# A change to a kernel

A Trainium2 kernel in raw Bass. Each change is traced through the code before it is run; then its result is given, and at the end why.

## The inputs

From the reference program:

~~~python
D_MODEL = 1024
BATCH = 1
SEQ = 1024
DEPTH = 1
ATT_HEADS = 16
ATT_HEAD_DIM = 64
KV_LATENT = 128
IDX_HEADS = 8
IDX_DIM = 64
TOPK_MAX = 256
Q_BLOCK = 128
REL_BUCKETS = 32
REL_MAX_DIST = 128
SSM_INNER = 2 * D_MODEL
SSM_HEAD_DIM = 64
SSM_HEADS = SSM_INNER // SSM_HEAD_DIM
SSM_GROUPS = 4
SSM_HEADS_PER_GROUP = SSM_HEADS // SSM_GROUPS
SSM_STATE = 128
SSM_CONV = 4
SSM_CHUNK = 128
SSM_XBC = SSM_INNER + 2 * SSM_GROUPS * SSM_STATE
FFN_DIM = 2816
FFN_CONV = 3
EPS = 1e-6
IN_SPLITS = (
    ATT_HEADS * ATT_HEAD_DIM,
    KV_LATENT,
    IDX_HEADS * IDX_DIM,
    IDX_DIM,
    IDX_HEADS,
    SSM_INNER,
    SSM_XBC,
    SSM_HEADS,
    D_MODEL,
    D_MODEL,
)
IN_COLS = sum(IN_SPLITS)
MEM_TOKENS = 256
ROPE_THETA = 10000.0
RMS_EPS = 1e-6
NEG_INF = -1e30
MLA_HEADS = 8
Q_LORA = 256
KV_LORA = 128
MLA_NOPE = 64
MLA_ROPE = 32
MLA_QK = MLA_NOPE + MLA_ROPE
MLA_V = 64
MLA_W = MLA_HEADS * MLA_V
DIFF_HEADS = 4
DIFF_D = 32
DIFF_V = 2 * DIFF_D
MEM_HEADS = 4
def setup_inputs(seed=0):
    out = dict(first_inputs(seed))
    for name, value in second_inputs(seed + 1).items():
        if name != "x":
            out[name + "_2"] = value
    return out
def setup_inputs(seed=0):
    import zlib
    import numpy as np
    out = dict(_drawn_inputs(seed))
    spreads = {}
    factors = {'kv_norm': 5.002,
     'conv_ssm_b': 6.474,
     'conv_ffn_b': 7.479,
     'norm_g_2': 8.0,
     'mla_q_norm_g_2': 8.0,
     'mla_kv_norm_g_2': 8.0,
     'mla_qn_g_2': 8.0,
     'mla_kn_g_2': 8.0,
     'diff_qn_g_2': 8.0,
     'diff_kn_g_2': 8.0,
     'diff_lambda_2': 3.97,
     'diff_subln_g_2': 8.0,
     'mem_norm_g_2': 8.0,
     'mem_qn_g_2': 8.0,
     'mem_kn_g_2': 8.0}
    for name, (base, spread) in spreads.items():
        noise = np.random.default_rng([zlib.crc32(name.encode()), seed]).standard_normal(out[name].shape)
        drawn = base * np.exp(spread * noise) if base else spread * noise
        out[name] = __import__('jax').numpy.asarray(drawn.astype(out[name].dtype))
    for name, factor in factors.items():
        out[name] = (out[name] * factor).astype(out[name].dtype)
    return out
~~~

## The kernel

This version passes the check below. Parts that the changes do not touch are left out, as marked.

~~~python
import math
from contextlib import ExitStack
import numpy as np
import concourse.bass as bass
from concourse import mybir
F32 = mybir.dt.float32
BF16 = mybir.dt.bfloat16
I32 = mybir.dt.int32
F32R = mybir.dt.float32r
ALU = mybir.AluOpType
ACT = mybir.ActivationFunctionType
AX = mybir.AxisListType
P = 128
S = 1024
D = 1024
TT = S // P
KT = D // P
EPS = 1e-6
HEADS, HD = 16, 64
# ... lines 20 to 25 left out
HPG = SSMH // GROUPS
CONV = 4
FFN = 2816
FT = FFN // P
# ... lines 30 to 33 left out
MEMT = 256
MLAH, NOPE, ROPE, MQK = 8, 64, 32, 96
DH, DD = 8, 32
MEMH = 4
LAM0 = 0.8 - 0.6 * math.exp(-0.3 * 0)
THETA = 10000.0
BIG = 1e30
# ... lines 41 to 46 stand in the diff
    large = exact + (np.log(np.maximum(n, 1).astype(np.float32) / exact)
                     / math.log(REL_MAX / exact) * (BUCKETS - exact)).astype(np.int32)
# ... lines 49 to 52 left out
def hybrid_two_blocks(nc, t):
    ctx = ExitStack()
    with ctx:
        def sb(name, shape, dt=F32):
            return ctx.enter_context(nc.sbuf_tensor(name, shape, dt))
        def sem(name):
            return ctx.enter_context(nc.semaphore(name))
        arena_at = -(-nc.sbuf_base // 32) * 32
        arena = sb("arena", [P, 49 * Kf])
        rounded_tiles = {}
        def rounded(off):
            if off not in rounded_tiles:
                rounded_tiles[off] = nc.alloc_sbuf_tensor_at(f"rounded{off}", [P, Kf], F32R,
                                                             offset=arena_at + int(off * Kf) * 4)
            return rounded_tiles[off][:, :]
        def at(off, *shape):
            o, n = int(off * Kf), int(np.prod(shape))
            v = arena[:, o:o + n]
            if len(shape) == 2:
                v = v.rearrange("p (a b) -> p a b", b=shape[1])
            if len(shape) == 3:
                v = v.rearrange("p (a b c) -> p a b c", b=shape[1], c=shape[2])
            return v
# ... lines 76 to 78 left out
        after = scan[:, 1, :]
# ... lines 80 to 97 left out
        r_dqn, r_dkn, r_sub = rows[:, 288:320], rows[:, 320:352], rows[:, 352:416]
# ... lines 99 to 117 left out
        x3_d = dram("x3_d", [P, TT * D])
# ... lines 119 to 124 left out
        tile_of, before = {}, {}
# ... lines 126 to 138 left out
        def completed(name):
            return filled[tile_of[name][0]], tile_of[name][1]
        def empty(name):
            return evacuated[tile_of[name][0]]
        def written(name):
            return evacuated[tile_of[name][0]], tile_of[name][1] + 1
# ... lines 145 to 165 stand in the diff
                                             for f, g, lo, hi, src in pieces], gate))
            if split:
                split_order.append(name)
        def loaded(name):
# ... lines 170 to 182 stand in the diff
        w_in2 = kp(t["w_in_2"][0])
        def w_cols(name, w, k0, kn, lo, n, gate=0, split=False):
            weight(name, [(kn, n, 0, n, w[:, k0:k0 + kn, lo:lo + n])], gate, split)
        def w_wide(name, w, kn, lo, n, gate=0, split=False):
            for k in range(0, kn, 2):
                w_cols((name, k), w, k, 2, lo, n, gate, split)
# ... lines 189 to 195 left out
        for j in range(8):
            w_cols(("q", j), w_in, 0, 8, O_Q + P * j, P, split=True)
        for c in range(4):
            w_wide(("z", c), w_in, 8, O_Z + 512 * c, 512, split=True)
        for g, o in enumerate((O_GS, O_GA)):
# ... lines 201 to 212 stand in the diff
            w_wide(("o", c), w_o, 8, 512 * c, 512, split=True)
        w_up, w_dn = kp(t["w_ffn_up"][0]), kp(t["w_ffn_down"][0])
        for j in range(FT):
            w_cols(("up", j, 0), w_up, 0, 8, P * j, P, split=True)
            w_cols(("up", j, 1), w_up, 0, 8, FFN + P * j, P, split=True)
        w_mem = kp(t["w_mem_kv_2"][0])
        w_wide(("dn", 0), w_dn, FT, 0, 512, split=True)
        w_wide("mem", w_mem, 8, 0, 512)
        w_wide(("dn", 1), w_dn, FT, 512, 512, split=True)
        IN2 = [(0, 416), (416, 512), (928, 512), (1440, 512), (1952, 512)]
        for c, (lo, n) in enumerate(IN2):
# ... lines 224 to 230 stand in the diff
        consts_made = sem("consts_made")
# ... lines 232 to 239 left out
        phase_done = sem("phase_done")
# ... lines 241 to 257 left out
        back_in = [sem(f"back_in{i}") for i in range(6)]
# ... lines 259 to 266 left out
        high_made = sem("high_made")
# ... lines 268 to 277 left out
        sq_ready = sem("sq_ready")
# ... lines 279 to 335 left out
        gate = at(40, S)
# ... lines 337 to 341 left out
        actT = at(16, FT, S)
        act_parts = [[[rounded(off + n) for n in range(2)] for off in offs]
                     for offs in ((12, 14), (8, 38))]
        memx, memT, memkv, kmT = (at(8, 2, D), at(10, KT, MEMT), at(40, 2, 512),
# ... lines 346 to 350 left out
        pA, pB, pZ = at(8, TT, 416), at(24, TT, 1024), at(32, TT, 1024)
# ... lines 352 to 356 left out
        qTm, kTm = at(0, MLAH, S), at(16, MLAH, S)
# ... lines 358 to 360 left out
        htmp = at(48.75, 256)
# ... lines 362 to 368 stand in the diff
        squared_n = {}
# ... lines 370 to 409 left out
        def stat_of(name, k=None):
            col, width = stat_at[name]
            return stat[:, col:col + width] if k is None else stat[:, col + k:col + k + 1]
        def rooted(name):
            return rstd_ready, stat_n[name]
        def bc(ap, n, axis=2):
            shape = list(ap.shape)
            return ap.unsqueeze(axis).broadcast_to(shape[:axis] + [n] + shape[axis:])
# ... lines 418 to 423 left out
        for i in range(TT):
            for h in range(HEADS):
                r, j = 64 * (h % 2), h // 2
                units1.append(unit(
                    "a", i, i + 1, qT[r:r + 64, j, i * P:(i + 1) * P],
                    lambda lo, hi, r=r, j=j: kT[r:r + 64, j, lo:hi],
                    lambda b, h=h: v[:, b, h * 64:h * 64 + 64], h=h,
                    mask=strip[:, (7 - i) * P:S] if i < 2 else negmask[:, score_off[i]:score_off[i] + (i + 1) * P]))
        units2 = []
        for i in range(TT):
            for h in range(MLAH):
                units2.append(unit(
                    "m", i, i + 1, qTm[0:MQK, h, i * P:(i + 1) * P],
                    lambda lo, hi, h=h: kTm[0:MQK, h, lo:hi],
                    lambda b, h=h: vM[:, b, h * 64:h * 64 + 64], h=h, mask=strip[:, (7 - i) * P:S]))
        for i in range(TT):
            for m in range(2 * DH // 2):
                r, j = 32 * (m % 4), m // 4
                units2.append(unit(
                    "d", i, i + 1, pB[r:r + 32, i, j * P:(j + 1) * P],
                    lambda lo, hi, r=r, j=j: pB[r:r + 32, lo // P:hi // P, 256 + j * P:256 + (j + 1) * P],
                    lambda b, m=m: pB[:, b, 512 + 64 * (m // 2):576 + 64 * (m // 2)], h=m,
                    mask=strip[:, (7 - i) * P:S]))
        for i in range(TT):
            for h in range(MEMH):
                r, j = 64 * (h % 2), h // 2
                units2.append(unit(
                    "e", i, 2, pB[r:r + 64, i, 768 + j * P:768 + (j + 1) * P],
                    lambda lo, hi, r=r, j=j: kmT[r:r + 64, j, lo:hi],
                    lambda b, h=h: memkv[:, b, 256 + h * 64:320 + h * 64], h=h, mask=strip[:, 0:256]))
        N1 = len(units1)
# ... lines 455 to 460 left out
        def _(pe):
# ... lines 462 to 466 left out
            def four(name, blocks):
                out = bank(name)
                pe.wait_ge(*vacated(name))
                for n, src in enumerate(blocks):
                    last = tr(out[:, n * P:(n + 1) * P], src)
                last.then_inc(full(name), 1)
# ... lines 473 to 502 left out
            def stationary_parts(name, wnames, xhigh, xlow, key=None, n0=0):
                for wn in wnames:
                    pe.wait_ge(*split(wn))
# ... lines 506 to 544 left out
            def attend(units, base, after_block):
                n = len(units)
                pending = None
                for s in range(n + 4):
                    if s < n:
                        u = units[s]
                        out = bank(("S", base + s), 1 if u["nk"] <= 4 else 2)
                        pe.wait_ge(*vacated(("S", base + s)))
                        pe.wait_ge(*vacated(("S", base + s), -1))
                        for lo, hi in chunks(u["nk"] * P):
                            last = mm(out[:, lo:hi], u["q"], u["k"](lo, hi))
                        last.then_inc(full(("S", base + s)), 1)
                    if pending is not None:
                        after_block(pending)
                        pending = None
                    if 0 <= s - 2 < n:
                        u, g = units[s - 2], base + s - 2
                        probs = rings_of(g)[1][g % 3]
                        pe.wait_ge(exp_ready, g + 1)
                        for grp in range(last_group(u) + 1):
                            out = bank(("T", g, grp))
                            pe.wait_ge(*vacated(("T", g, grp)))
                            for b in range(4 * grp, min(4 * grp + 4, u["nk"])):
                                last = tr(out[:, (b - 4 * grp) * P:(b - 4 * grp + 1) * P], probs[:, b * P:(b + 1) * P])
                            last.then_inc(full(("T", g, grp)), 1)
                    if 0 <= s - 3 < n:
                        u, g = units[s - 3], base + s - 3
                        pT = rings_of(g)[2][g % 3]
                        pe.wait_ge(*written(("T", g, last_group(u))))
                        out = bank(("O", g))
                        pe.wait_ge(*vacated(("O", g)))
                        for b in range(u["nk"]):
                            last = mm(out[:, 0:64], pT[:, b * P:(b + 1) * P], u["v"](b), b == 0, b == u["nk"] - 1)
                        last.then_inc(full(("O", g)), 1)
                        if u["ph"] == "a" and u["h"] == HEADS - 1:
                            pending = u["i"]
# ... lines 581 to 589 left out
            mm(out[0:HEADS, 0:384], relb[0:BUCKETS, :], onehot[0:BUCKETS, :]).then_inc(full("bias"), 1)
# ... lines 591 to 659 left out
            def att_transposed(i):
                pe.wait_ge(*written(("O", HEADS * i + HEADS - 1)))
# ... lines 662 to 684 left out
            def ssd_tail(n):
# ... lines 686 to 690 left out
                for h in range(HPG):
                    lo = (HPG * g + h) * 64
# ... lines 693 to 726 left out
            for half in range(2):
                for j in range(KT):
                    stationary_parts(("so", half, j), [("so", half, j)], yhi, ylo, "y" if j == 0 else None, 8 * half)
# ... lines 730 to 736 stand in the diff
            for tt in range(TT):
# ... lines 738 to 749 stand in the diff
                    for half in range(2):
                        pe.wait_ge(*written(("mx", tt, half)))
                for k in range(0, 8, 2):
                    pe.wait_ge(*loaded(("mem", k)))
                ws = [weight_at(("mem", k), 512) for k in range(0, 8, 2)]
                for tt in range(2):
                    out = bank(("mem", tt))
                    pe.wait_ge(*vacated(("mem", tt)))
                    for k in range(KT):
                        last = mm(out, memT[:, k, tt * P:(tt + 1) * P], ws[k // 2][:, k % 2, :], k == 0, k == KT - 1)
# ... lines 760 to 767 stand in the diff
                    pe.wait_ge(*vacated(("dn", c, tt)))
                for k in range(FT):
                    if k % 2 == 0:
                        pe.wait_ge(*split((("dn", c), k)))
# ... lines 772 to 782 left out
                    else:
                        last.then_inc(dn_spent, 1)
                        if k % 2:
# ... lines 786 to 791 stand in the diff
                    pe.wait_ge(*written(("h3", tt, half)))
            for c, (lo, n) in enumerate(IN2):
                token_rows_parts(("in2", c), n, 8, h3hi, h3lo, "h3" if c == 0 else None)
            pe.wait_ge(heads_ready, 3)
            for x in (0, 1, 2, 3, 6, 7):
# ... lines 797 to 803 stand in the diff
            pe.wait_ge(w_small_in, 32)
# ... lines 805 to 848 left out
        def _(sp):
# ... lines 850 to 852 left out
            for name, m, r0, n in COLS:
                sp.dma_start(row_stage[r0:r0 + n, m, :], row_ap(name)).then_inc(consts_in, 16)
            taps = row_ap("conv_ffn_w")
            sp.dma_start(row_stage[0:88, 2, :], taps[0:88, :]).then_inc(consts_in, 16)
            sp.dma_start(row_stage[0:44, 3, :], taps[88:132, :]).then_inc(consts_in, 16)
            sp.dma_start(onehot[0:BUCKETS, :], t["buckets"]).then_inc(consts_in, 16)
            sp.dma_start(relb[0:BUCKETS, :], t["rel_bias"]).then_inc(consts_in, 16)
            for tt in range(TT):
                sp.dma_start(x_tok[:, tt, :], t["x"][0, tt * P:(tt + 1) * P, :]).then_inc(x_in[tt], 16)
            for name, dst in ROWS:
                src = t[name]
                n = src.shape[-1]
                sp.dma_start(dst, bass.AP(src.tensor, src.offset, [[0, P], [1, n]])).then_inc(rows_in, 16)
            def relative_bias():
                sp.wait_ge(*written("bias"))
                src = bias_row[0:HEADS, :].unsqueeze(1).broadcast_to([HEADS, P, 384])
                sp.dma_start(bias_d, src).then_inc(bias_out, 16)
                sp.wait_ge(bias_out, 16)
                src = bass.AP(bias_d.tensor, P - 1, [[384 - 1, P], [P * 384, HEADS], [1, 256]])
                sp.dma_start(biasT, src).then_inc(bias_in, 16)
            def gate_rows():
                sp.wait_ge(phase_done, 4 * 3)
                for c in range(TT):
                    if c >= 2:
                        sp.wait_ge(gated, c - 1)
                    sp.dma_start(zc[c % 2], z_d[c * P:(c + 1) * P, :]).then_inc(z_in[c % 2], 16)
            def branch_inputs():
                sp.wait_ge(*completed(("so", 0, KT - 1)))
                sp.dma_start(attTd.rearrange("p k s -> p (k s)"), attT_d).then_inc(back_in[1], 16)
            def tokens_again():
                sp.wait_ge(phase_done, 4 * 1)
                sp.dma_start(hT.rearrange("p k s -> p (k s)"), hT_d).then_inc(back_in[0], 16)
            def residual():
                sp.wait_ge(*completed(("ao", KT - 1)))
                sp.dma_start(x1E, t["x"][0].rearrange("(a p) n -> p a n", p=P)).then_inc(x_again, 16)
            def mla_weights():
# ... lines 889 to 907 stand in the diff
            sp.wait_ge(out_done, 16 * TT)
        @block.gpsimd
        def _(pool):
# ... lines 911 to 916 left out
            def split_weights(*names):
                for name in names:
                    n = 416 if name[0] == ("in2", 0) else P
                    raw = weight_at(name, n)
                    high_part, low_part = parts_at(name, n)
                    pool.wait_ge(*loaded(name))
                    pool.tensor_copy(high_part, raw)
                    pool.drain()
                    pool.tensor_tensor(out=low_part, in0=raw, in1=high_part.bitcast(F32),
                                       op=ALU.subtract).then_inc(weights_split, 1)
# ... lines 927 to 954 left out
            for n in range(NG + 5):
# ... lines 956 to 970 left out
                if n >= 5 and (n - 5) % GROUPS == 0:
# ... lines 972 to 976 left out
                    pool.wait_ge(z_in[cc % 2], 16 * (cc // 2 + 1))
# ... lines 978 to 1005 stand in the diff
                if n < TT:
# ... lines 1007 to 1010 left out
            split_weights(*[(("in2", 1), k) for k in range(0, 8, 2)])
            power("cc")
            split_weights(*[(("in2", c), k) for c in (2, 3) for k in range(0, 8, 2)])
            power("dd")
# ... lines 1015 to 1029 stand in the diff
                act.wait_ge(*completed(name))
                src = psum_of(name) if src is None else src
                act.activation(out, src, func, scale=scale).then_inc(empty(name), 1)
# ... lines 1033 to 1038 left out
            def scale_tile(name, key, src, buf, tt, first=False):
                if not first and tt >= 2:
                    act.wait_ge(*completed((key, tt - 2, 1)))
                act.wait_ge(*rooted(name))
# ... lines 1043 to 1096 left out
            for n in range(2 * KT):
# ... lines 1098 to 1101 left out
                act.wait_ge(*written(("gate", g, j)))
# ... lines 1103 to 1116 left out
            def attend(units, base):
                n = len(units)
                for s in range(n + 3):
                    if s < n:
                        u, g = units[s], base + s
                        scores_ring, probs_ring, _ = rings_of(g)
                        act.wait_ge(*written(("S", g)))
                        if s >= 3:
                            act.wait_ge(*completed(("T", g - 3, last_group(units[s - 3]))))
                        w = u["nk"] * P
                        act.activation(probs_ring[g % 3][:, 0:w], scores_ring[g % 2][:, 0:w], ACT.Exp, scale=-1.0,
                                       bias=negmax[:, g % 4:g % 4 + 1],
                                       accum_out=rsum[:, g % 8:g % 8 + 1]).then_inc(exp_ready, 1)
                    if 0 <= s - 3 and units[s - 3]["ph"] == "a" and units[s - 3]["h"] == HEADS - 1:
                        i = units[s - 3]["i"]
                        for half in range(2):
                            copy(attT[:, 4 * half:4 * half + 4, i * P:(i + 1) * P], ("aT", i, half),
                                 psum_of(("aT", i, half)).rearrange("p (a b) -> p a b", b=P))
                        act.wait_ge(*written(("aT", i, 1)))
                        act.dma_start(attT_d.rearrange("p (k s) -> p k s", k=KT)[:, :, i * P:(i + 1) * P],
                                      attT[:, :, i * P:(i + 1) * P]).then_inc(attT_out, 16)
                    if 0 <= s - 1 < n:
                        u, g = units[s - 1], base + s - 1
                        if s - 1 >= 3:
                            act.wait_ge(*completed(("O", g - 3)))
                        pT = rings_of(g)[2][g % 3]
                        for grp in range(last_group(u) + 1):
                            w = min(4, u["nk"] - 4 * grp) * P
                            copy(pT[:, grp * 512:grp * 512 + w], ("T", g, grp), psum_of(("T", g, grp))[:, 0:w])
# ... lines 1146 to 1149 left out
            act.wait_ge(back_in[0], 16)
# ... lines 1151 to 1158 left out
            for n in range(NG + 4):
# ... lines 1160 to 1177 left out
                if n >= 6 and (n - 6) % GROUPS == 0:
                    cc = (n - 6) // GROUPS
                    act.wait_ge(*rooted(("ssd", cc)))
# ... lines 1181 to 1195 left out
            def gate_again(n):
                act.dma_start(gate, gate_d[n // KT, n % KT]).then_inc(gate_in, 16)
# ... lines 1198 to 1202 left out
            for n in range(1, 2 * KT + 1):
# ... lines 1204 to 1206 left out
                if n in (4, 5):
                    act.wait_ge(back_in[1], 16)
                    for k in range(4 * (n - 4), 4 * (n - 4) + 4):
                        high_part(ahi[k], attTd[:, k, :])
# ... lines 1211 to 1217 stand in the diff
                    square_sum(("h2", n), x1E[:, n, :], junkE).then_inc(squared, 1)
                    act.dma_start(x1_d[:, n * D:(n + 1) * D], x1E[:, n, :]).then_inc(x1_out, 16)
                if n >= 1:
# ... lines 1221 to 1227 stand in the diff
                act.wait_ge(*written(("ug", j)))
                g = actT[:, j, :]
# ... lines 1230 to 1233 left out
            act.dma_start(x1.rearrange("p a n -> p (a n)"), x1_d).then_inc(back_in[2], 16)
            for k in range(FT):
# ... lines 1236 to 1238 left out
                if k == 3:
                    act.wait_ge(mem_in, 16)
                    for tt in range(2):
                        square_sum(("mem", tt), memx[:, tt, :], hs3[:, tt, :]).then_inc(squared, 1)
# ... lines 1243 to 1245 left out
                        scale_tile(("mem", tt), "mx", memx[:, tt, :], hs3, tt)
            act.wait_ge(*completed(("dn", 0, TT - 1)))
            nf = t["norm_final"]
            act.dma_start(nfb, bass.AP(nf.tensor, nf.offset, [[0, P], [1, D]])).then_inc(nf_in, 16)
            lv = t["diff_lambda_2"]
# ... lines 1251 to 1265 stand in the diff
                    act.wait_ge(*written(("dn", 1, n)))
                    square_sum(("x3", n), x1[:, n, :], junkG).then_inc(squared, 1)
                if 2 <= n < TT + 2:
                    act.wait_ge(resid, n - 1)
                    act.dma_start(x3_d[:, (n - 2) * D:(n - 1) * D], x1[:, n - 2, :]).then_inc(x3_out, 16)
                    square_sum(("h3", n - 2), x1[:, n - 2, :], junkG).then_inc(squared, 1)
                if n >= 3:
                    if n < 5:
                        act.wait_ge(*completed(("mx", n - 3, 1)))
# ... lines 1275 to 1306 left out
            for tt in range(TT + 1):
# ... lines 1308 to 1327 left out
                for key, dst, scale in (("qTm", qTm, -MQK ** -0.5), ("kTm", kTm, 1.0)):
                    for half in range(2):
                        name = (key, tt - 1, half)
                        copy(dst[0:MQK, 4 * half:4 * half + 4, (tt - 1) * P:tt * P], name,
                             psum_of(name)[0:MQK, :].rearrange("p (a b) -> p a b", b=P), scale=scale)
            end_phase(act)
            act.wait_ge(phase_done, 4 * 9)
# ... lines 1335 to 1340 stand in the diff
                    copy(yT2[:, 4 * half:4 * half + 4, tt * P:(tt + 1) * P], name,
# ... lines 1342 to 1346 left out
        def _(dve):
            def tt_(out, a, b, op):
                return dve.tensor_tensor(out=out, in0=a, in1=b, op=op)
            def stt(out, a, scalar, b, op0, op1):
                return dve.scalar_tensor_tensor(out=out, in0=a, scalar=scalar, in1=b, op0=op0, op1=op1)
            def mean(name, n):
                v = stat_of(name)
                dve.tensor_scalar(v, v, 1.0 / n, EPS, ALU.mult, ALU.add).then_inc(mean_ready, 1)
            def heads(ap, n):
                return ap.rearrange("p (h c) -> p h c", h=n)
            def with_gain(key, dst, m, col, tiles):
                for tt in tiles:
                    for half in range(2):
# ... lines 1360 to 1362 left out
                        tt_(dst[:, 4 * half:4 * half + 4, tt * P:(tt + 1) * P], src, bc(g, P), ALU.mult).then_inc(empty((key, tt, half)), 1)
            def low_part(name, out, src, high_part):
                dve.wait_ge(*high(name))
                return tt_(out, src, high_part.bitcast(F32), ALU.subtract).then_inc(parts_made, 1)
# ... lines 1367 to 1374 left out
            dve.tensor_copy(bias_row[0:HEADS, :], psum_of("bias")[0:HEADS, 0:384]).then_inc(empty("bias"), 1)
# ... lines 1376 to 1388 left out
            dve.wait_ge(*rooted("ckv"))
            tt_(c_lat, c_lat, bc(stat_of("ckv"), LAT), ALU.mult).then_inc(heads_ready, 1)
            n = 0
            for i in range(2, TT):
                nk = (i + 1) * P
                sc = scores[:, score_off[i]:score_off[i] + nk]
                for h in range(IDXH):
# ... lines 1396 to 1399 left out
                    else:
                        stt(sc, rel[:, n % 2, 0:nk], w, sc, ALU.mult, ALU.add).then_inc(relu_used, 1)
# ... lines 1402 to 1449 left out
            for tt in range(TT):
                for half in range(2):
# ... lines 1452 to 1460 stand in the diff
                        dve.wait_ge(*completed(("S", g)))
                        out = psum_of(("S", g))
                        if u["ph"] == "a":
                            lo = max(0, w - 256)
# ... lines 1465 to 1471 left out
                    if s >= 3:
# ... lines 1473 to 1478 left out
                        dve.wait_ge(*completed(("O", g)))
# ... lines 1480 to 1498 left out
                        ins.then_inc(empty(("O", g)), 1)
# ... lines 1500 to 1518 left out
            def ssd_front(c):
                for g in range(GROUPS):
# ... lines 1521 to 1527 left out
                    tt_(heads(xdt[c % 2][:, span], HPG), src, bc(dt[:, c, hs_], 64), ALU.mult).then_inc(empty(("xt", c, g)), 1)
# ... lines 1529 to 1531 left out
            def ssd_mix(n):
# ... lines 1533 to 1541 left out
                tt_(m, m, bc(cbm[c % 2][:, g * P:(g + 1) * P], HPG, 1), ALU.mult).then_inc(mixed, 1)
# ... lines 1543 to 1580 left out
            for j in range(KT):
                m = mergedT[:, j, :]
                dve.wait_ge(*written(("so", 0, j)))
                dve.wait_ge(*completed(("so", 1, j)))
                tt_(m, m, psum_of(("so", 1, j)), ALU.add).then_inc(empty(("so", 1, j)), 1)
                dve.drain()
                dve.wait_ge(gate_in, 16 * (j + 1))
                tt_(m, m, gate, ALU.mult).then_inc(merged_ready, 1)
# ... lines 1589 to 1591 left out
            for j in range(KT + 1):
                if j < KT:
# ... lines 1594 to 1596 left out
                    tt_(gate, gate, psum_of(("ao", j)), ALU.mult).then_inc(empty(("ao", j)), 1)
                    dve.drain()
                    tt_(m, m, gate, ALU.add).then_inc(merged_ready, 1)
# ... lines 1600 to 1606 stand in the diff
                tt_(part, part, psum_of((key, c, tt)), ALU.add).then_inc(empty((key, c, tt)), 1)
            dve.wait_ge(x_again, 16)
            for tt in range(TT):
                add_to(x1E, "o", 0, tt)
            for n in range(TT + 5):
                if n < TT:
                    add_to(x1E, "o", 1, n)
                if 1 <= n <= TT:
                    dve.wait_ge(squared, squared_n[("h2", n - 1)])
                    mean(("h2", n - 1), D)
# ... lines 1617 to 1625 stand in the diff
            for j in range(FT):
                pair = [(actT[:, j, :], ("ug", j), j), (accF[j % 2], ("uv", j), FT + j)]
                for a, name, ch in pair:
# ... lines 1629 to 1634 left out
                    for m in (1, 0):
                        if m == 0:
                            dve.drain()
                        ins = stt(a[:, 2 - m:S], u[:, 0:S - 2 + m], cols[:, 2, 44 * m + ch:44 * m + ch + 1], a[:, 2 - m:S],
                                  ALU.mult, ALU.add)
                    ins.then_inc(empty(name), 1)
# ... lines 1641 to 1647 stand in the diff
                if k == 5:
                    for tt in range(2):
                        dve.wait_ge(squared, squared_n[("mem", tt)])
                        mean(("mem", tt), D)
            dve.wait_ge(back_in[2], 16)
# ... lines 1653 to 1658 stand in the diff
            tt_(sq4, km, km, ALU.mult)
            dve.drain()
            dve.reduce_sum(stat_of("memk"), dsq[:, 0:512].rearrange("p (a c) -> p a c", c=64), axis=AX.X)
            dve.drain()
            mean("memk", 64)
            dve.wait_ge(*rooted("memk"))
            r = stat_of("memk").rearrange("p (a h) -> p a h", a=2)
            for tt in range(2):
                tt_(km[:, tt], km[:, tt], bc(r[:, tt], 64), ALU.mult)
            dve.drain()
# ... lines 1669 to 1675 stand in the diff
                add_to(x1, "dn", 1, tt)
            dve.wait_ge(nf_in, 16)
            for n in range(TT + 2):
# ... lines 1679 to 1681 left out
                if 1 <= n < TT + 1:
                    dve.wait_ge(*rooted(("x3", n - 1)))
# ... lines 1684 to 1734 left out
            dve.wait_ge(*rooted("cc"))
            tt_(pA[:, :, 0:256], pA[:, :, 0:256], bc(cc[:, 0:TT], 256), ALU.mult)
            tt_(pA[:, :, 256:384], pA[:, :, 256:384], bc(cc[:, TT:2 * TT], 128), ALU.mult).then_inc(heads_ready, 1)
# ... lines 1738 to 1755 left out
            dve.wait_ge(*rooted("dd"))
# ... lines 1757 to 1774 left out
            dve.wait_ge(*rooted("mqm"))
# ... lines 1776 to 1779 left out
            for tt in range(TT):
                q = heads(pB[:, tt, 768:1024], 4)
                ins = tt_(q, q, bc(r_mqn, 4, 1), ALU.mult)
# ... lines 1783 to 1789 stand in the diff
                    dve.wait_ge(sq_made, 2 * tt + n + 1)
                    dve.reduce_sum(stat_of((key, tt)), squares, axis=AX.X).then_inc(empty(name), 1)
                    dve.drain()
                    mean((key, tt), MQK)
            head_squares(0)
            for tt in range(TT):
                sides = (("mq", qtok[tt % 2], r_qn), ("mk", ktok[tt % 2], r_kn))
                for key, x, gain in sides:
                    xh = heads(x, MLAH)
                    dve.wait_ge(*rooted((key, tt)))
# ... lines 1800 to 1803 left out
                    rotate(xh[:, :, 64:96].rearrange("p h (a c) -> p h a c", a=2), tt, MLAH, htmp).then_inc(heads_ready, 1)
                    dve.drain()
                if tt < TT - 1:
# ... lines 1807 to 1827 stand in the diff
                low_part(("y2", k), y2lo[k], yT2[:, k, :], y2hi[k])
            dve.wait_ge(back_in[3], 16)
# ... lines 1830 to 1849 left out
~~~

## The check

Each version is built for the chip and then run in the instruction-level simulator with its race detector on. The run must end, and the outputs must be finite and agree with the reference within bounds. A version can fail by a data race, a semaphore race, a deadlock, NaN or inf, wrong values, a read of memory that it has not written, or a refusal by the build. The simulator fills memory that was never written with NaN and refuses most reads of bytes that still belong to an earlier tile. The race detector takes semaphore waits and drains, with what follows from them, as order. Queue order serves between TensorE's matmuls and transposes, except in the row-tile case below; on another engine it does not order a compute instruction's write after an earlier compute instruction's read, whatever the distance. It also counts as data races, when nothing orders them, two engines on one PSUM bank and 32-partition quadrant, reads included; two matmuls from different row tiles of one tiling mode into one bank and quadrant; and two Pool instructions in which different Q7 cores both read or both write the same 16 partitions, the cores being counted from each operand's start partition. A wait on an engine's compute instruction covers its earlier compute instructions. Most reads of SBUF or PSUM bytes last written under another tensor's name are refused, padding included.

## Change 1, to the kernel above

~~~diff
--- before.py
+++ after.py
@@ -41,6 +41,7 @@
 LOW, TAKEN, SPLIT = -3e38, -3.4e38, -3.2e38
 Kf = 1024
 W_SLOTS = 8
+EXTRA_SLOTS = (10, 11, 14, 15)
 def bucket_table():
     n = np.maximum(255 - np.arange(384), 0)
     exact = BUCKETS // 2
@@ -145,21 +146,24 @@
         def vacated(name, k=0):
             b, count = before[name][k]
             return evacuated[b], count + 1
-        wslot_in = [sem(f"wslot_in{i}") for i in range(W_SLOTS)]
+        wslot_in = [sem(f"wslot_in{i}") for i in range(W_SLOTS + len(EXTRA_SLOTS))]
         weights_split = sem("weights_split")
-        weights, slot_count = {}, [0] * W_SLOTS
-        slot_user, next_slot = [None] * W_SLOTS, [0]
+        weights, slot_count = {}, [0] * len(wslot_in)
+        slot_user, next_slot = [None] * len(wslot_in), [0]
         order = []
         split_order = []
         spent_by = {}
-        def weight(name, pieces, gate=0, split=False):
+        def slot_at(i):
+            return 41 + i if i < W_SLOTS else EXTRA_SLOTS[i - W_SLOTS]
+        def weight(name, pieces, gate=0, split=False, extra=None):
             n = 2 if split else 1
             i = next_slot[0]
-            i = (i + i % n) % W_SLOTS
-            next_slot[0] = (i + n) % W_SLOTS
+            i = (i + i % n) % W_SLOTS if extra is None else W_SLOTS + extra
+            if extra is None:
+                next_slot[0] = (i + n) % W_SLOTS
             earlier = [u for u in dict.fromkeys(slot_user[i:i + n]) if u is not None]
             slot_user[i:i + n] = [name] * n
-            base = arena[:, (41 + i) * Kf:(42 + i) * Kf]
+            base = at(slot_at(i), Kf)
             slot_count[i] += 16 * len(pieces)
             weights[name] = (i, slot_count[i])
             order.append((name, i, earlier, [(base[:, 0:f * g].rearrange("p (a b) -> p a b", b=g)[:, :, lo:hi], src)
@@ -170,13 +174,13 @@
             i, count = weights[name]
             return wslot_in[i], count
         def weight_at(name, n):
-            base = arena[:, (41 + weights[name][0]) * Kf:(42 + weights[name][0]) * Kf]
+            base = at(slot_at(weights[name][0]), Kf)
             return base[:, 0:(Kf // n) * n].rearrange("p (a b) -> p a b", b=n)
         def split(name):
             return weights_split, split_order.index(name) + 1
         def parts_at(name, n):
             i = weights[name][0]
-            return [rounded(41 + s)[:, 0:(Kf // n) * n].rearrange("p (a b) -> p a b", b=n) for s in (i + 1, i)]
+            return [rounded(slot_at(s))[:, 0:(Kf // n) * n].rearrange("p (a b) -> p a b", b=n) for s in (i + 1, i)]
         def kp(ap):
             return ap.rearrange("(k p) n -> p k n", p=P)
         w_in = kp(t["w_in"][0])
@@ -201,12 +205,14 @@
             for j in range(KT):
                 w_cols(("gate", g, j), w_in, 0, 8, o + P * j, P, split=True)
         PH_SSM, PH_MERGE, PH_OUT2 = 2, 4, 10
+        LAST_MLA = TT * (HEADS + MLAH) - 1
         for j in range(XT):
             w_cols(("x", j), w_in, 0, 8, O_X + P * j, P, PH_SSM, True)
         w_so, w_ao, w_o = kp(t["w_ssm_out"][0]), kp(t["w_att_out"][0]), kp(t["w_out"][0])
+        next_slot[0] = 6
         for half in range(2):
             for j in range(KT):
-                w_cols(("so", half, j), w_so, 8 * half, 8, P * j, P, PH_MERGE, True)
+                w_cols(("so", half, j), w_so, 8 * half, 8, P * j, P, PH_MERGE if (half, j) != (0, 0) else 3, True)
         for j in range(KT):
             w_cols(("ao", j), w_ao, 0, 8, P * j, P, PH_MERGE, True)
         for c in range(2):
@@ -224,7 +230,10 @@
             w_wide(("in2", c), w_in2, 8, lo, n, split=True)
         w_o2 = kp(t["w_out_2"][0])
         for c in range(2):
-            w_wide(("o2", c), w_o2, 8, 512 * c, 512, PH_OUT2, True)
+            for k in range(0, 8, 2):
+                first = c == 0 and k < 4
+                weight((("o2", c), k), [(2, 512, 0, 512, w_o2[:, k:k + 2, 512 * c:512 * c + 512])],
+                       ("O", LAST_MLA) if first else PH_OUT2, True, k if first else None)
         x_in = [sem(f"x_in{i}") for i in range(TT)]
         consts_in = sem("consts_in")
         rows_in = sem("rows_in")
@@ -362,7 +371,7 @@
         A2 = rings(41, (43, 44, 45), 46)
         od, odsq = at(8, TT, 256), at(12, TT, 256)
         yT2, xo = at(0, KT, S), at(16, TT, D)
-        y2hi, y2lo = [[rounded(off + k) for k in range(KT)] for off in (8, 0)]
+        y2hi, y2lo = [[rounded(off + k) for k in range(KT)] for off in (24, 0)]
         def rings_of(g):
             return A1 if g < N1 else A2
         stat_col, stat_n, stat_at = {}, {}, {}
@@ -730,7 +739,6 @@
             for j in range(KT):
                 stationary_parts(("ao", j), [("ao", j)], ahi, alo, "att" if j == 0 else None)
             end_phase(pe)
-            pe.wait_ge(phase_done, 4 * 5)
             for c in range(2):
                 token_rows_parts(("o", c), 512, 8, mhi, mlo, "m" if c == 0 else None)
             norm_tiles("h2", hsE, TT, range(TT))
@@ -738,12 +746,10 @@
                 for half in range(2):
                     pe.wait_ge(*written(("h2", tt, half)))
             end_phase(pe)
-            pe.wait_ge(phase_done, 4 * 6)
             for j in range(FT):
                 stationary_parts(("ug", j), [("up", j, 0)], h2hi, h2lo, "h2" if j == 0 else None)
                 stationary_parts(("uv", j), [("up", j, 1)], h2hi, h2lo)
             end_phase(pe)
-            pe.wait_ge(phase_done, 4 * 7)
             def memory():
                 norm_tiles("mx", hs3, 2 * TT, range(2))
                 for tt in range(2):
@@ -760,8 +766,6 @@
                     last.then_inc(full(("mem", tt)), 1)
                 for k in range(0, 8, 2):
                     spent_by[("mem", k)] = completed(("mem", 1))
-                pe.wait_ge(sq_ready, 1)
-                four(("kmT",), [memkv[:, n % 2, (n // 2) * P:(n // 2 + 1) * P] for n in range(4)])
             for c in range(2):
                 outs = [bank(("dn", c, tt)) for tt in range(TT)]
                 for tt in range(TT):
@@ -786,6 +790,8 @@
                             spent_by[(("dn", c), k - 1)] = dn_spent, down_step(c, k)
                 if c == 0:
                     memory()
+            pe.wait_ge(sq_ready, 1)
+            four(("kmT",), [memkv[:, n % 2, (n // 2) * P:(n // 2 + 1) * P] for n in range(4)])
             norm_tiles("h3", hs3, 2 * TT + 2, range(TT))
             for tt in range(TT):
                 for half in range(2):
@@ -797,7 +803,6 @@
                 for half in range(2):
                     four(("dT", x, half), [pB[:, 4 * half + n, x * P:(x + 1) * P] for n in range(4)])
             end_phase(pe)
-            pe.wait_ge(phase_done, 4 * 8)
             for k in range(3):
                 for half in range(2):
                     four(("cqT", k, half), [pA[:, 4 * half + n, k * P:(k + 1) * P] for n in range(4)])
@@ -889,19 +894,19 @@
                 sp.wait_ge(phase_done, 4 * 8)
                 sp.dma_start(wuq, kp(t["w_uq_2"][0])).then_inc(w_small_in, 16)
                 sp.dma_start(wukv, t["w_ukv_2"][0]).then_inc(w_small_in, 16)
-            ahead = {"w_uk": relative_bias, ("x", 0): tokens_again, ("so", 0, 0): gate_rows,
+            ahead = {"w_uk": relative_bias, ("x", 0): tokens_again, ("so", 0, 1): gate_rows,
                      ("so", 1, 4): branch_inputs, (("o", 1), 0): residual, (("o2", 0), 0): mla_weights}
             for n, (name, slot, earlier, pieces, gate) in enumerate(order):
                 if name in ahead:
                     ahead[name]()
                 for tile in earlier:
                     sp.wait_ge(*spent_by[tile])
-                if gate:
+                if isinstance(gate, tuple):
+                    sp.wait_ge(*completed(gate))
+                elif gate:
                     sp.wait_ge(phase_done, 4 * gate)
                 for dst, src in pieces:
                     sp.dma_start(dst, src).then_inc(wslot_in[slot], 16)
-                if n == len(order) - 1:
-                    sp.dma_start(xo.rearrange("p a n -> p (a n)"), x3_d).then_inc(back_in[3], 16)
             for tt in range(TT):
                 sp.wait_ge(*written(("o2", 1, tt)))
                 sp.dma_start(t["out"][0, tt * P:(tt + 1) * P, :], xo[:, tt, :]).then_inc(out_done, 16)
@@ -978,28 +983,26 @@
                     pool.tensor_tensor(out=yb[cc % 2], in0=yb[cc % 2], in1=zc[cc % 2], op=ALU.mult).then_inc(gated, 1)
                 if n >= 6 and (n - 6) % GROUPS == 0:
                     power(("ssd", (n - 6) // GROUPS))
+            split_weights(("so", 0, 0))
             end_phase(pool)
             pool.wait_ge(phase_done, 4 * 4)
-            split_weights(*[("so", half, j) for half in range(2) for j in range(KT)])
+            split_weights(*[("so", half, j) for half in range(2) for j in range(KT) if half or j])
             split_weights(*[("ao", j) for j in range(KT)])
             end_phase(pool)
-            pool.wait_ge(phase_done, 4 * 5)
             split_weights(*[(("o", c), k) for c in range(2) for k in range(0, 8, 2)])
             power(*[("h2", i) for i in range(TT)])
             end_phase(pool)
-            pool.wait_ge(phase_done, 4 * 6)
             for j in range(FT):
                 split_weights(("up", j, 0), ("up", j, 1))
             end_phase(pool)
-            pool.wait_ge(phase_done, 4 * 7)
             for k in range(0, FT, 2):
                 split_weights((("dn", 0), k))
                 if k == 8:
                     power(("mem", 0), ("mem", 1))
-            for k in range(0, 8, 2):
+            for k in range(0, 4, 2):
                 split_weights((("dn", 1), k))
             power("memk")
-            for k in range(8, FT, 2):
+            for k in range(4, FT, 2):
                 split_weights((("dn", 1), k))
             split_weights(*[(("in2", 0), k) for k in (0, 2, 4)])
             for n in range(TT + 2):
@@ -1015,15 +1018,16 @@
             split_weights(*[(("in2", 4), k) for k in range(0, 8, 2)])
             power("mqm")
             end_phase(pool)
-            pool.wait_ge(phase_done, 4 * 8)
             for tt in range(TT):
                 power(("mq", tt), ("mk", tt))
             end_phase(pool)
             pool.wait_ge(phase_done, 4 * 9)
+            split_weights(*[(("o2", 0), k) for k in (0, 2)])
             power("sub")
             end_phase(pool)
             pool.wait_ge(phase_done, 4 * 10)
-            split_weights(*[(("o2", c), k) for c in range(2) for k in range(0, 8, 2)])
+            split_weights(*[(("o2", 0), k) for k in (4, 6)])
+            split_weights(*[(("o2", 1), k) for k in range(0, 8, 2)])
         @block.scalar
         def _(act):
             def copy(out, name, src=None, func=ACT.Copy, scale=1.0):
@@ -1211,7 +1215,6 @@
                 if n > KT:
                     high_part(mhi[n - KT - 1], mergedT[:, n - KT - 1, :])
             end_phase(act)
-            act.wait_ge(phase_done, 4 * 5)
             for n in range(TT + 1):
                 if n < TT:
                     act.wait_ge(*written(("o", 1, n)))
@@ -1221,7 +1224,7 @@
                     scale_tile(("h2", n - 1), "h2", x1E[:, n - 1, :], hsE, n - 1)
             act.wait_ge(x1_out, 16 * TT)
             end_phase(act)
-            act.wait_ge(phase_done, 4 * 6)
+            act.wait_ge(*written(("h2", TT - 1, 1)))
             for k in range(KT):
                 high_part(h2hi[k], h2T[:, k, :])
             for j in range(FT):
@@ -1251,15 +1254,16 @@
             act.dma_start(lamv, bass.AP(lv.tensor, lv.offset, [[0, P], [32, 4], [1, 32]])).then_inc(pos_in, 16)
             act.dma_start(pos_i, t["positions_2"][0].rearrange("(a p) -> p a", p=P),
                           allow_slow_non_contiguous=True).then_inc(pos_in, 16)
-            for tt in range(2):
-                copy(memkv[:, tt, :], ("mem", tt))
+            act.wait_ge(*completed(("mx", 1, 1)))
             act.drain()
             for k in range(FT):
                 if k >= 2:
                     act.wait_ge(dn_spent, down_step(1, k - 2))
                 high_part(act_parts[1][k % 2][0], actT[:, k, :])
                 if k == 1:
-                    copy(kmT.rearrange("p a b -> p (a b)"), ("kmT",))
+                    for tt in range(2):
+                        copy(memkv[:, tt, :], ("mem", tt))
+            copy(kmT.rearrange("p a b -> p (a b)"), ("kmT",))
             act.wait_ge(*completed(("dn", 1, TT - 1)))
             for n in range(TT + 3):
                 if n < TT:
@@ -1335,6 +1339,7 @@
             attend(units2, N1)
             end_phase(act)
             act.wait_ge(phase_done, 4 * 10)
+            act.dma_start(xo.rearrange("p a n -> p (a n)"), x3_d).then_inc(back_in[3], 16)
             for tt in range(TT):
                 for half in range(2):
                     name = ("yT2", tt, half)
@@ -1452,9 +1457,11 @@
                     dve.wait_ge(*completed(("v", tt, half)))
                     dve.tensor_copy(v[:, tt, half * 512:half * 512 + 512], psum_of(("v", tt, half))).then_inc(empty(("v", tt, half)), 1)
             dve.wait_ge(bias_in, 16)
-            def attend(units, base):
+            def attend(units, base, between={}):
                 n = len(units)
                 for s in range(n + 3):
+                    if s in between:
+                        between[s]()
                     if s < n:
                         u, g = units[s], base + s
                         w = u["nk"] * P
@@ -1600,7 +1607,6 @@
                 if j >= 1:
                     low_part(("m", j - 1), mlo[j - 1], mergedT[:, j - 1, :], mhi[j - 1])
             end_phase(dve)
-            dve.wait_ge(phase_done, 4 * 5)
             def add_to(x, key, c, tt):
                 part = x[:, tt, c * 512:(c + 1) * 512]
                 dve.wait_ge(*completed((key, c, tt)))
@@ -1617,9 +1623,9 @@
                 if n >= 5:
                     with_gain("h2", h2T, 1, 16, [n - 5])
             end_phase(dve)
-            dve.wait_ge(phase_done, 4 * 6)
             for k in range(KT):
                 low_part(("h2", k), h2lo[k], h2T[:, k, :], h2hi[k])
+            dve.wait_ge(phase_done, 4 * 6)
             def gate_times_value(j):
                 dve.wait_ge(silu_made, j + 1)
                 tt_(actT[:, j, :], actT[:, j, :], accF[j % 2], ALU.mult)
@@ -1641,7 +1647,6 @@
             dve.drain()
             gate_times_value(FT - 1)
             end_phase(dve)
-            dve.wait_ge(phase_done, 4 * 7)
             for k in range(FT):
                 hi, lo = act_parts[0][k % 2]
                 low_part(("act", 0, k), lo, actT[:, k, :], hi)
@@ -1653,6 +1658,9 @@
             for tt in range(TT):
                 add_to(x1, "dn", 0, tt)
             with_gain("mx", memT, 1, 32, range(2))
+            for k in range(2):
+                hi, lo = act_parts[1][k % 2]
+                low_part(("act", 1, k), lo, actT[:, k, :], hi)
             dve.wait_ge(*written(("mem", 1)))
             km = memkv[:, :, 0:256].rearrange("p a (h c) -> p a h c", c=64)
             sq4 = dsq[:, 0:512].rearrange("p (a h c) -> p a h c", a=2, c=64)
@@ -1669,7 +1677,7 @@
             for tt in range(2):
                 ins = tt_(km[:, tt], km[:, tt], bc(r_mkn, 4, 1), ALU.mult)
             ins.then_inc(sq_ready, 1)
-            for k in range(FT):
+            for k in range(2, FT):
                 hi, lo = act_parts[1][k % 2]
                 low_part(("act", 1, k), lo, actT[:, k, :], hi)
             for tt in range(TT):
@@ -1783,7 +1791,6 @@
             ins.then_inc(heads_ready, 1)
             dve.drain()
             end_phase(dve)
-            dve.wait_ge(phase_done, 4 * 8)
             def head_squares(tt):
                 for n, (key, name, w) in enumerate((("mq", ("uq", tt), MQK), ("mk", ("ukv", tt), 128))):
                     squares = psum_of(name)[:, 0:MLAH * w].rearrange("p (h c) -> p h c", c=w)[:, :, 0:MQK]
@@ -1807,21 +1814,28 @@
                     head_squares(tt + 1)
             end_phase(dve)
             dve.wait_ge(phase_done, 4 * 9)
-            attend(units2, N1)
-            dve.drain()
-            tt_(odsq, od, od, ALU.mult)
-            dve.drain()
-            dve.reduce_sum(stat_of("sub"), odsq.rearrange("p a (h c) -> p (a h) c", c=64), axis=AX.X)
-            dve.drain()
-            mean("sub", 64)
-            o3 = od.rearrange("p a (h c) -> p (a h) c", c=64)
-            dve.wait_ge(*rooted("sub"))
-            tt_(o3, o3, bc(stat_of("sub"), 64), ALU.mult)
-            dve.drain()
-            tt_(o3, o3, bc(r_sub, 32, 1), ALU.mult)
-            dve.drain()
-            zd = pZ[:, :, 512:768]
-            stt(zd, od, 1.0 - LAM0, zd, ALU.mult, ALU.mult)
+            def by_head(x, a):
+                return x[:, 2 * a:2 * a + 2, :].rearrange("p a (h c) -> p (a h) c", c=64)
+            def sub_squares(a):
+                dve.drain()
+                tt_(odsq[:, 2 * a:2 * a + 2, :], od[:, 2 * a:2 * a + 2, :], od[:, 2 * a:2 * a + 2, :], ALU.mult)
+                dve.drain()
+                dve.reduce_sum(stat_of("sub")[:, 8 * a:8 * a + 8], by_head(odsq, a), axis=AX.X)
+                if a == TT // 2 - 1:
+                    dve.drain()
+                    mean("sub", 64)
+            def sub_scale(a):
+                o3, zd = by_head(od, a), pZ[:, 2 * a:2 * a + 2, 512:768]
+                dve.wait_ge(*rooted("sub"))
+                tt_(o3, o3, bc(stat_of("sub")[:, 8 * a:8 * a + 8], 64), ALU.mult)
+                dve.drain()
+                tt_(o3, o3, bc(r_sub, 8, 1), ALU.mult)
+                dve.drain()
+                stt(zd, od[:, 2 * a:2 * a + 2, :], 1.0 - LAM0, zd, ALU.mult, ALU.mult)
+            after_diff = TT * (MLAH + DH) + 3
+            between = {after_diff + a: lambda a=a: sub_squares(a) for a in range(TT // 2)}
+            between.update({after_diff + 10 + a: lambda a=a: sub_scale(a) for a in range(TT // 2)})
+            attend(units2, N1, between)
             end_phase(dve)
             dve.wait_ge(phase_done, 4 * 10)
             for k in range(KT):
~~~

### Trace

1. Hunks in order.
- `EXTRA_SLOTS = (10, 11, 14, 15)` adds four arena slots and four semaphores. `slot_at` maps index 0..7 to 41..48 and 8..11 to 10, 11, 14, 15.
- `next_slot[0] = 6` puts `("so",0,0)` in slots 6,7 with gate 3. `("o2",0)` k=0,2 go to the extra slots, gated by `("O", LAST_MLA)`.
- `y2hi` moves from 8..15 to 24..31.
- PE loses phase waits 5, 6, 7 and 8. The `kmT` transposes move behind the second down product.
- SP: `gate_rows` moves to `("so",0,1)`, tuple gates appear, and the `xo` load leaves.
- Pool: waits 5..8 go, `("so",0,0)` and two o2 tiles are split early, and memk moves.
- Act: wait 5 goes, wait 6 becomes `written(("h2",7,1))`, the `memkv` and `kmT` copies move, and the `xo` load arrives.
- DVE: waits 5, 7 and 8 go, wait 6 moves, two low parts move up, and the "sub" work goes inside `attend`.

2. Slot arithmetic. For k=0, extra=0, i=8: raw and low part at arena 10, high part at `rounded(11)`. For k=2, extra=2, i=10: raw at 14, high at 15. `earlier` is empty for both. `next_slot` is not advanced. `(o2,0),4` and later use regular slots with gate 10. Pool's order 0, 2, 4, 6, then c=1 equals `split_order`, so `weights_split` counts match.

3. Is the tuple gate the right unit? N1 is 8*16=128, and the m units are 128..191. `LAST_MLA` = 8*24-1 = 191. `completed` looks up a bank and count assigned when PE is emitted, before SP. Completion of O 191 covers every PE read of `vM`. DVE's `od` covers columns 8 and 9, `odsq` covers 12 and 13, `qTm` 0..7, `kTm` 16..23, `pB` 24..31, `pZ` 32..39, `memkv` 40, and the A2 rings lie from 41. None of the printed live tensors touches 10, 11, 14 or 15. `pA` reaches 11.25, but its last reads precede attention. The placement of `vM` and `kmT` is left out. If `kmT` stood in 10..11 or 12..15, the e units would meet the new writes; no printed line shows it there or elsewhere. This stays open.

4. Does `y2hi` at 24..31 hit a reader? `pB` is read by d and e units. Act writes `y2hi` after `phase_done` 40, which PE reaches only after attention. `yT2` occupies 0..7 and `xo` 16..23. The `d` outputs are in `pZ`, at 32..39. Separate.

5. `xo` on Act: issued after 40, so the `kTm` reads are over. Its source `x3_d` was written by Act's DMAs in phase 8. The old SP issue relied on the same barrier, and DVE still waits `back_in[3]`. The x3_out wait line is left out.

6. Can removed waits let one engine's later increments satisfy another's barrier? DVE waits 24. A seventh increment would come from Pool after 44 up tiles, but only four split tiles fit in eight slots. The next load needs PE to spend one, and PE's banks need DVE's convolution, which lies behind the wait. PE and Act need the same convolution. So exactly the six increments per engine reach 24. For 32, SP's `mla_weights` loads `wuq`. PE's ninth increment needs `w_small_in` 32, Pool's needs the mq means, and DVE's needs the uq results. All lie behind SP's wait. For 28 the Act line is left out; PE's eighth increment needs Act's down parts.

7. Phase 5 to 6. DVE's `add_to(x1E...)` needs completed "o" banks and `x_again`, which SP issued after `("ao",7)`. Act starts squares after `written(("o",1,n))`. PE reads `mhi`, `mlo` in program order ahead. `h2T` is written only after PE's h2 transposes, which follow all o products.

8. Phase 6 to 7. Act's `high_part(h2hi...)` may overwrite what Act read. The chain is scale_tile, PE transpose, DVE gain, then `written(("h2",7,1))`. That is a semaphore chain, needed since queue order alone does not close a write after a read. Act had already waited `x1_out`. DVE's low parts wait `high`. The convolution writing `actT` waits 24, after the x1 stores. Closed by the moved wait.

9. Phase 7 to 8. DVE's low part of `("act",0,k)` waits Act's high part, which sits after Act's phase line (left out). PE waits on parts. Nothing else of PE or DVE is issued early.

10. Second down product, deadlock question. PE wants eight banks vacated, the mem banks among them. Act: waits `("mx",1,1)`, drains, high parts k=0 and 1 with no `dn_spent` wait, then copies `memkv`, vacating mem. DVE: low parts 0 and 1 first, then `written(("mem",1))`, squares, mean. Pool splits `(dn,1)` 0 and 2, which need only slots from finished `(dn,0)` tiles, then powers memk. PE k=0 therefore has split, high and low. Act k=2 waits for PE's first step, which needs nothing from memk. DVE resumes after `rooted`. No cycle.

11. Overlap there: `act_parts[1]` is 8, 9, 38, 39, and `memx` is 8, 9. Act's reads of `memx` end before its drain. DVE's write to 9 waits for Act's high part. PE's mem product reads `memT` at 10, 11, untouched. The new wait on mx protects `hs3`. `dsq`'s place is left out.

12. `kmT`: PE transposes after all dn steps and `sq_ready`; its bank is vacated by DVE's `add_to(x1,"dn",1,..)`, which depends on PE completions only. Act copies it before waiting on dn 7. PE then does h3, whose tiles follow Act. No cycle.

13. PE without wait 8 reads `pA` for cqT. `heads_ready` 3 was already awaited, and the scaling of `pA` is its second increment. DVE's `htmp` at 48.75 lies in slot 7, but rotate needs uq results, after PE's in2 products. Ordered.

14. "sub" work. after_diff = 8*16+3 = 131. Step 130 consumes O index 127, the last diff unit. Steps 131..134 square, with mean at a=3 after a drain; 141..144 scale. n=160, so the loop runs to 162. Widths: 2 tiles*4 heads = 8 columns, 8*4 = 32 in total. `od`, `odsq` slices are consistent, with drains between dependents. Pool may be delayed by the o2 splits, which depend on O 191 only. The `odsq` write at 12, 13 follows completed diff units, so `vM` is dead.

15. `("so",0,0)` at 47, 48 during phase 4: SP waits 12 and the previous users' `spent_by`. Pool splits it before its end_phase. `gate_rows` follows it on SP, still with its own wait. What the SSD buffers hold at 47 and 48 is left out; nothing printed puts one there.

16. Weighing. No printed line yields a fault. The riskiest new access is the early o2 load and split in 10, 11, 14, 15 from the d units on, closed for `vM` by `sp.wait_ge(*completed(gate))` and open only for the unseen placement of `kmT`. If that fails, a race would show first. The forecast is a pass, with that reserve.

Verdict before the run: it passes the check (chance of passing: 66 in 100).

### Result

The version passed the check.

## Why change 1 passed

A near version failed with a data race:

~~~text
RaceCondition: Single-core race (core 0)
READ(arena) without proper synchronization with prior op WRITE(arena) which is DVE instruction #1609, but this READ is only synchronized with DVE instructions through #1608.
Prior Instruction I-25257 : DVE TensorTensor wait:S[filled4]>=141 out=[dt.float32@arena_set+8576:[[50176, 128], [1024, 4], [1, 128]]] in=[dt.float32@psum_set+2048:[[4096, 128], [1, 512]], dt.float32@cols_set+144:[[512, 128], [1, 4], [0, 128]]] op=AluOpType.mult  update:S[evacuated4]++1
[cut]
~~~

From that version to this one:

~~~diff
--- before.py
+++ after.py
@@ -1225,4 +1225,5 @@
             act.wait_ge(x1_out, 16 * TT)
             end_phase(act)
+            act.wait_ge(*written(("h2", TT - 1, 1)))
             for k in range(KT):
                 high_part(h2hi[k], h2T[:, k, :])
~~~

The easiest place to break was Act's start on the `h2` parts. The removed `act.wait_ge(phase_done, 4 * 6)` had made Act wait for all of DVE's `with_gain("h2", h2T, ...)` writes. Act then runs `high_part(h2hi[k], h2T[:, k, :])`, which reads every token tile of `h2T`. The passing version keeps that order with `act.wait_ge(*written(("h2", TT - 1, 1)))`. This names DVE's last gain increment, and a wait on an engine's compute instruction covers its earlier compute instructions.

The near version differs only by lacking this line. Its message names a DVE TensorTensor multiply into the arena that waits on a filled bank and reads `cols` at 144 elements, which is 1*128 + 16. That matches `with_gain("h2", h2T, 1, 16, [n - 5])`, half 0. The output offset 8576 = 8*1024 + 384, so token tile 3. The reader is not named. It is likely Act's `high_part`, since only Act lost order between the two versions; it was ordered only through DVE #1608, one short of #1609.

The deciding rule, that a cross-engine read after a write must be ordered by semaphore waits and drains or what follows from them, comes from the check and the message. The skill's overview also says that engines synchronise only through semaphores. A run of the near version on a chip: not run.

The trace in hindsight. Step 8 decided it: it followed `scale_tile`, the transpose and DVE's gain to `written(("h2",7,1))`. Its reason is partly false: "needed since queue order alone does not close a write after a read". The wait is needed first for a read after a write across engines, Act reading `h2T` after DVE's multiply. Step 16 then ranked the early `("o2", 0)` load as riskiest, while the near version broke at `h2T`.

Steps 3, 5, 6, 9, 11 and 15 rested partly on left-out lines, as they said. Step 13's count of `heads_ready` and step 12's owner of the `kmT` bank also rest on unprinted lines. The pass settles in the simulator the doubts over `kmT`, `dsq`, the SSD buffers and the store wait.

When a phase barrier is removed before an engine reads a tile that another engine fills piece by piece, check that a wait remains that covers the producer's last write to that tile, here `written(("h2", TT - 1, 1))`.
